# A change to a kernel

A Trainium2 kernel in Tile for eight cores. Each change is traced through the code before it is run; then its result is given, and at the end why.

## The inputs

From the reference program:

~~~python
D_MODEL = 2048
BATCH = 1
SEQ = 128
DEPTH = 2
DEC_BATCH = 1
DEC_SEQ = 512
PAST_LEN = 128
GRID_W = 64
N_DIR = 2
EPS = 1e-6
ROPE_BASE = 10000.0
GLA_HEADS = 6
GLA_DK = 64
GLA_DV = 128
GLA_WIDTH = GLA_HEADS * GLA_DV
GLA_QK_WIDTH = GLA_HEADS * GLA_DK
GLA_LORA = 16
GLA_CHUNK = 64
GLA_GATE_NORM = 16.0
GLA_LOG_DECAY_MIN = -1.0
CM_GROUPS = 4
CM_GROUP_DIM = 128
CM_WIDTH = CM_GROUPS * CM_GROUP_DIM
CM_CHUNK = 128
RW_HEADS = 12
RW_HEAD_DIM = 64
RW_WIDTH = RW_HEADS * RW_HEAD_DIM
RW_DECAY_LORA = 64
RW_ICLR_LORA = 64
RW_GN_EPS = 64e-5
MIX_WIDTH = GLA_WIDTH + CM_WIDTH + RW_WIDTH
SPLIT_SIZES = (GLA_QK_WIDTH, GLA_QK_WIDTH, GLA_WIDTH, GLA_WIDTH, GLA_LORA,
               CM_WIDTH, CM_WIDTH, CM_WIDTH,
               RW_WIDTH, RW_WIDTH, RW_WIDTH, RW_WIDTH, RW_DECAY_LORA, RW_ICLR_LORA)
IN_WIDTH = 7056
kernel_name = 'hybrid_gla_chunkmlp_rwkv7_dit_step'
_first_inputs = setup_float32
_narrow_inputs = setup_float32
~~~

The reference program's inputs, by name, type and shape, before any split over the cores:

~~~text
x_prompt: bfloat16 [1, 128, 2048]
x_sample: bfloat16 [1, 512, 2048]
state_gla: bfloat16 [1, 2, 2, 6, 64, 128]
state_rwkv: bfloat16 [1, 2, 2, 12, 64, 64]
c: bfloat16 [1, 2048]
c_ctx: bfloat16 [2048]
w_mod: bfloat16 [2, 2048, 6144]
b_mod: bfloat16 [2, 6144]
norm_w: bfloat16 [2, 2048]
w_in: bfloat16 [2, 2048, 7056]
w_out: bfloat16 [2, 2048, 2048]
gla_a2: bfloat16 [2, 2, 16, 384]
gla_a_bias: bfloat16 [2, 2, 384]
gla_norm_w: bfloat16 [2, 768]
cm_norm_w: bfloat16 [2, 512]
cm_ws: bfloat16 [2, 4, 128, 128]
cm_bs: bfloat16 [2, 4, 128]
rw_w0: bfloat16 [2, 2, 768]
rw_w2: bfloat16 [2, 2, 64, 768]
rw_a0: bfloat16 [2, 2, 768]
rw_a2: bfloat16 [2, 2, 64, 768]
rw_kk: bfloat16 [2, 768]
rw_ka: bfloat16 [2, 768]
rw_rk: bfloat16 [2, 12, 64]
rw_gn_w: bfloat16 [2, 768]
final_norm_w: bfloat16 [2048]
~~~

## The kernel

This version passes the check below. Parts that the changes do not touch are left out, as marked.

~~~python
import numpy as np
import ml_dtypes
from contextlib import ExitStack
from concourse import mybir
import concourse.bass as bass
ACT = mybir.ActivationFunctionType
ALU = mybir.AluOpType
BF = mybir.dt.bfloat16
F32 = mybir.dt.float32
I32 = mybir.dt.int32
NCORE = 8
T = 640
NT = 5
NCH = 10
C0 = float(np.exp(-0.5))
SEGS = ((0, 0, 128), (1, 128, 640))
def input_shard_spec():
    return {}
def _consts():
    p = np.arange(128)
    q = p % 64
    b = p // 64
# ... lines 23 to 46 left out
    mm = m % 64
# ... lines 48 to 72 left out
    return arr.astype(ml_dtypes.bfloat16), off
def kernel(tc, ins, outs):
    with ExitStack() as es:
        _build(es, tc, ins, outs)
def _build(es, tc, ins, outs):
    nc = tc.nc
    es.enter_context(nc.allow_low_precision(reason="bf16 data"))
    GR = [list(range(NCORE))]
# ... lines 81 to 94 left out
    def tab(vals):
        e = vals[0]
        slope = vals[1] - vals[0]
        if slope:
            e = e + slope * pid
        for j in range(1, 8):
            d = vals[j] - vals[j - 1] - slope
            if d:
                e = e + d * ((pid + (8 - j)) >> 3)
        return nc.s_assert_within(e, min(vals), max(vals), skip_runtime_bounds_check_because="a table over the 8 core indices") if not isinstance(e, int) else e
    def PB(w="R"):
        return pb.tile([128, 1024], F32, name="pb" + w)
    def PS(dt=F32):
        return psm.tile([128, 512 if dt == F32 else 1024], dt, name="pst")
    def V(t, lo, n):
        return t[:, lo:lo + n]
    mm = nc.tensor.matmul
    arr, off = _consts()
    cdram = nc.inline_tensor(arr)
    CW = arr.shape[1]
    C = cst.tile([128, CW], BF, name="C")
    CE = off["tri"][0]
    nc.sync.dma_start(out=C[:, 0:CE], in_=cdram[:, 0:CE])
    def cc_(k, lo=0, n=None):
        o, w = off[k]
        return C[:, o + lo:o + (w if n is None else lo + n)]
# ... lines 121 to 129 left out
    MK = cst.tile([128, 4], F32, name="MK")
    nc.sync.dma_start(out=MK[:], in_=mkd[bass.ds(pid, 1), :, :].rearrange("a p c -> (a p) c"))
    R = list(range(8))
# ... lines 133 to 137 left out
    prm = cst.tile([128, 128], BF, name="prm")
    nc.vector.memset(prm[:], 0.0)
    ROW = {}
    rr = [0]
    def addrow(name, n, at=None):
        if at is not None:
            rr[0] = at
        ROW[name] = rr[0]
        rr[0] += n
        return ROW[name]
    def load_wmod(l, parts, r_=None):
        v = ins["w_mod"][l].rearrange("(kt p) n -> p kt n", p=128)
        r_ = {} if r_ is None else r_
        for s in parts:
            t = wm_p.tile([128, 16, 256], BF, name="wmod")
            nc.sync.dma_start(out=t[:], in_=v[:, :, bass.ds(256 * pid + 2048 * s, 256)])
            r_[s] = t
        return r_
    def two(v):
        return v.rearrange("r (a n) -> r a n", n=64)
    def pair_rows(v, r0, n):
        w = v.rearrange("r (g n) -> r g n", n=64)
        nc.scalar.dma_start(out=prm[r0:r0 + n, :].rearrange("r (a n) -> r a n", a=2), in_=w[:, bass.ds(pid, 2, step=4), :])
# ... lines 161 to 171 left out
    xin = st.tile([128, 2, T], BF, name="rh")[:].rearrange("p a b -> p (a b)").rearrange("p (t n) -> p t n", t=NT)
# ... lines 173 to 179 left out
        for nm in ("rw_kk", "rw_ka", "rw_gn_w"):
# ... lines 181 to 194 left out
    PR = cst.tile([128, 128], F32, name="PR")
    def prm_t(lo, hi_):
        pp_ = PS(BF)
        nc.tensor.transpose(pp_[:, 0:64], prm[lo:hi_, :], ident[lo:hi_, lo:hi_])
        nc.vector.tensor_copy(PR[:, lo:hi_], pp_[:, 0:64])
    prm_t(0, 64)
    def col(name, i=0):
        r = ROW[name] + i
        return PR[:, r:r + 1]
    t4 = [0, 0, 0, 0, 1, 1, 1, 1]
    oG = [0 if c < 6 else c - 5 for c in R]
    def offs(a, second):
        return tab([a + 64 * c for c in R]), tab(second)
    WSPEC = {
# ... lines 209 to 223 left out
    WORD = ["WA", "LO", "K", "R", "V", "QK", "GV", "RG", "GG"]
    def load_win(l, names, d=None, gate=None):
        v = ins["w_in"][l].rearrange("(kt p) n -> p kt n", p=128)
        d = {} if d is None else d
        for nm in names:
            t = wp.tile([128, 16, 16 if nm == "LO" else 128], BF, name="w" + nm)
# ... lines 230 to 238 left out
    def load_wout(l, gate=None):
        t = wp.tile([128, 8, 2, 256], BF, name="wout")
        v = ins["w_out"][l]
        if gate is not None:
            gate(t)
        cs = bass.ds(256 * pid, 256)
        nc.sync.dma_start(out=t[:, 0:6, 1, :], in_=v[0:768, cs].rearrange("(s p) n -> p s n", p=128))
        nc.sync.dma_start(out=t[:, 6:8, 1, :], in_=v[768:1024, cs].rearrange("(s p) n -> p s n", p=128))
        nc.sync.dma_start(out=t[0:64, :, 0, :], in_=v[1280:1792, cs].rearrange("(s p) n -> p s n", p=64))
        nc.sync.dma_start(out=t[64:128, 0:4, 0, :], in_=v[1024:1280, cs].rearrange("(s p) n -> p s n", p=64))
        nc.sync.dma_start(out=t[64:128, 4:8, 0, :], in_=v[1792:2048, cs].rearrange("(s p) n -> p s n", p=64))
        return t
    def load_small(l, eng):
        d = {}
        W2 = wp2.tile([128, 2, 128], BF, name="W2")
        A2 = wp2.tile([128, 2, 128], BF, name="A2")
# ... lines 255 to 262 left out
        GA2 = wp2.tile([128, 2, 64], BF, name="GA2")
# ... lines 264 to 266 left out
        BSG = wp2.tile([128, 128], BF, name="BSG")
# ... lines 268 to 270 left out
        BSR = wp2.tile([128, 128], BF, name="BSR")
        eng.dma_start(out=BSR[:], in_=ins["cm_bs"][l, gR, :].to_broadcast([128, 128]))
        WS = t1p.tile([128, 2, 128], BF, name="WS")
        eng.dma_start(out=WS[:, 0, :], in_=ins["cm_ws"][l, gG, :, :].rearrange("a i j -> (a i) j"))
        eng.dma_start(out=WS[:, 1, :], in_=ins["cm_ws"][l, gR, :, :].rearrange("a i j -> (a i) j"))
        SI = t1p.tile([128, 2, 128], BF, name="SI")
# ... lines 277 to 280 left out
        SGI = wp2.tile([128, 128], BF, name="SGI")
# ... lines 282 to 286 left out
    def derive(l, d):
        WS, SI, BSG, BSR = d["WS"], d["SI"], d["BSG"], d["BSR"]
        p = PS(BF)
        WST = wp2.tile([128, 2, 128], BF, name="WST")
        for i in range(2):
            nc.tensor.transpose(p[:, i * 128:(i + 1) * 128], WS[:, i, :], ident)
        nc.any.tensor_copy(WST[:].rearrange("p a n -> p (a n)"), p[:, 0:256])
        p = PS(BF)
        for i in range(2):
            nc.tensor.transpose(p[:, i * 128:(i + 1) * 128], SI[:, i, :], ident)
        SIT = wp2.tile([128, 2, 128], BF, name="SIT")
        nc.any.tensor_copy(SIT[:].rearrange("p a n -> p (a n)"), p[:, 0:256])
        PC = wp2.tile([128, 16], F32, name="PC")
        ka = col("rw_ka", l)
        nc.vector.tensor_scalar(PC[:, 0:1], ka, 0.5, None, ALU.mult)
        nc.vector.tensor_scalar(PC[:, 1:2], ka, -0.5, 1.0, ALU.mult, ALU.add)
        for d_ in range(2):
            nc.vector.tensor_scalar(PC[:, 2 + d_:3 + d_], col("rw_a0", 2 * l + d_), 0.5, None, ALU.mult)
        nc.vector.tensor_tensor(PC[:, 4:5], col("rw_gn_w", l), MK[:, 0:1], ALU.mult)
        nc.vector.tensor_tensor(PC[:, 5:6], col("cmR", l), MK[:, 1:2], ALU.mult)
        nc.vector.tensor_tensor(PC[:, 6:7], col("gla_norm", l), MK[:, 2:3], ALU.mult)
        nc.vector.tensor_tensor(PC[:, 7:8], col("cmG", l), MK[:, 3:4], ALU.mult)
        RKB = wp2.tile([128, 128], BF, name="RKB")
        nc.vector.tensor_tensor(PC[:, 8:9], col("rw_rk", l), MK[:, 0:1], ALU.mult)
        nc.vector.tensor_scalar(RKB[:], cc_("bo"), PC[:, 8:9], None, ALU.mult)
        nc.vector.tensor_scalar(BSG[:], BSG[:], MK[:, 3:4], None, ALU.mult)
        nc.vector.tensor_scalar(BSR[:], BSR[:], MK[:, 1:2], None, ALU.mult)
        d.update(WST=WST, SIT=SIT, PC=PC, RKB=RKB)
    xT = cst.tile([128, 2, T], F32, name="xT")
# ... lines 316 to 321 left out
    sc_t = cst.tile([128, 32], F32, name="sc_t")
    nc.scalar.activation(sc_t[:], PR[:, cr:cr + 32], ACT.Tanh, scale=0.5)
    nc.vector.tensor_scalar(sc_t[:], sc_t[:], 0.5, 0.5, ALU.mult, ALU.add)
    SC = cst.tile([128, 2, 16], BF, name="SC")
    nc.vector.tensor_tensor(SC[:].rearrange("p a k -> p (a k)"), sc_t[:], PR[:, cr:cr + 32], ALU.mult)
    MOD = [cst.tile([128, 6, 2], F32, name=f"mod{l}") for l in range(2)]
    def modulation(l, wmod, parts):
        M = MOD[l]
        for s in parts:
            p = PS()
            for j in range(2):
                for kt in range(16):
                    mm(p[:, 2 * j:2 * j + 2], lhsT=wmod[s][:, kt, j * 128:(j + 1) * 128], rhs=SC[:, :, kt],
                       start=kt == 0, stop=kt == 15)
            bm = ROW["b_mod"] + 6 * l + 2 * s
            nc.vector.tensor_tensor(M[:, 2 * s:2 * s + 2, :], p[:, 0:4].rearrange("p (b c) -> p b c", c=2),
                                    PR[:, bm:bm + 2].unsqueeze(2).to_broadcast([128, 2, 2]), ALU.add)
            if s == 1:
                for j in range(2):
                    nw = col("norm_w", 2 * l + j)
                    nc.vector.tensor_scalar(M[:, 2 + j, :], M[:, 2 + j, :], 1.0, nw, ALU.add, ALU.mult)
        return M
    def rsqrt_small(ps, n, scale, eps, op=ALU.add):
        xs = tp.tile([128, 10], F32, name="rs_x")
        it = tp.tile([128, 10], I32, name="rs_i")
        y = tp.tile([128, 10], F32, name="rs_y")
        tt = tp.tile([128, 10], F32, name="rs_t")
        nc.vector.tensor_scalar(xs[:, 0:n], ps, scale, eps, ALU.mult, op)
        nc.vector.tensor_scalar(it[:, 0:n], xs[:, 0:n].bitcast(I32), 1, None, ALU.logical_shift_right)
        nc.vector.tensor_scalar(y[:, 0:n].bitcast(I32), it[:, 0:n], -1.0, float(0x5F3759DF), ALU.mult, ALU.add)
        nc.vector.tensor_scalar(xs[:, 0:n], xs[:, 0:n], -0.5, None, ALU.mult)
        for _ in range(2):
            nc.vector.tensor_tensor(tt[:, 0:n], y[:, 0:n], y[:, 0:n], ALU.mult)
            nc.vector.tensor_tensor(tt[:, 0:n], tt[:, 0:n], xs[:, 0:n], ALU.mult)
            nc.vector.scalar_tensor_tensor(y[:, 0:n], tt[:, 0:n], 1.5, y[:, 0:n], ALU.add, ALU.mult)
        return y
    def rsqrt_act(ps, n, scale, eps_ap):
        xs = tp.tile([128, 10], F32, name="rq_x")
        y = tp.tile([128, 10], F32, name="rq_y")
        nc.scalar.activation(xs[:, 0:n], ps, ACT.Sqrt, scale=scale, bias=eps_ap)
        nc.vector.reciprocal(y[:, 0:n], xs[:, 0:n])
        return y
    def stats(pieces, nh, rhs_n):
        p = PS()
        for t in range(NT):
            for i, (sq, rhs) in enumerate(pieces):
                mm(p[:, t * nh:(t + 1) * nh], lhsT=sq[:, t * 128:(t + 1) * 128], rhs=rhs,
                   start=i == 0, stop=i == len(pieces) - 1)
        return p[:, 0:NT * nh]
    def bcast(y, nh, which="R"):
        w = 128 // nh
        yb_ = tp.tile([128, 10], BF, name="ybf")
        nc.vector.tensor_copy(yb_[:, 0:NT * nh], y[:, 0:NT * nh])
        p = PB(which)
        for t in range(NT):
            for h in range(nh):
                mm(p[h * w:(h + 1) * w, t * 128:(t + 1) * 128], lhsT=yb_[:, t * nh + h:t * nh + h + 1].to_broadcast([128, w]),
                   rhs=ident, start=True, stop=True)
        return p[:, 0:T]
    def gather(dst, src, pat, tag):
        with tc.collective(replica_groups=GR, shared_outs=[dst], sems=1) as cc:
            (recv,) = cc.sems
            inc = cc.remote_dma_broadcast_einops(dst, src, remote_sem=recv, repeat=pat)
            cc.wait_inc(recv, inc, acquire=[dst])
    def rms(tag):
        sq = [sb("xsq0"), sb("xsq1")]
        for j in range(2):
            nc.scalar.activation(sq[j], xT[:, j, :], ACT.Square)
        p = stats([(sq[0], cc_("ones", 0, 1)), (sq[1], cc_("ones", 0, 1))], 1, 1)
        mine = tp.tile([128, NT], F32, name="ssm")
        every = tp.tile([128, 8, NT], F32, name="sse")
        nc.vector.tensor_copy(mine[:], p)
        gather(every[:], mine[:], "R p j -> S p R j", tag)
        tot = tp.tile([128, NT], F32, name="sst")
        nc.vector.tensor_reduce(tot[:], every[:].rearrange("p r j -> p j r"), mybir.AxisListType.X, ALU.add)
        y = rsqrt_act(tot[:], NT, 1.0 / 2048.0, EPS[:, 0:1])
        return bcast(y, 1), tot
    MT = cst.tile([128, 2, NCH, 128], BF, name="MT")
    nc.gpsimd.memset(MT[:], 0.0)
    ZB = cst.tile([128, 128], BF, name="ZB")
    nc.gpsimd.memset(ZB[:], 0.0)
    SH = cst.tile([128, 2, 80], BF, name="SH")
# ... lines 404 to 406 left out
    EPS = cst.tile([128, 2], F32, name="EPS")
    nc.gpsimd.memset(EPS[:, 0:1], 1e-6)
    nc.gpsimd.memset(EPS[:, 1:2], 64e-5)
    lnq = cst.tile([128, 1], F32, name="lnq")
    nc.gpsimd.memset(lnq[:], float(np.log(0.125)))
    def make_h(l, M, gate1=None, gate2=None):
        hT = big.tile([128, 8, 2, T], BF, name="xch")
        bc, tot = rms(f"r{l}")
        if gate1 is not None:
            gate1(tot)
        h = st.tile([128, 2, T], BF, name="OM")
        for j in range(2):
            tmp = sb("htmp", dt=F32)
            nc.vector.tensor_tensor(tmp[:], xT[:, j, :], bc, ALU.mult)
            for cd, a, b in SEGS:
                if j == 0:
                    nc.scalar.activation(h[:, j, a:b], tmp[:, a:b], ACT.Identity, scale=M[:, 2 + j, cd:cd + 1],
                                         bias=M[:, j, cd:cd + 1])
                else:
                    nc.vector.tensor_scalar(h[:, j, a:b], tmp[:, a:b], M[:, 2 + j, cd:cd + 1], M[:, j, cd:cd + 1],
                                            ALU.mult, ALU.add)
        with tc.collective(replica_groups=GR, shared_outs=[hT[:]], sems=2) as cc:
            for j in range(2):
                cc.remote_dma_broadcast_einops(hT[:, :, j, :], h[:, j, :], remote_sem=cc.sems[j], repeat="R p f -> S p R f")
            for j in range(2):
                cc.wait_inc(cc.sems[j], 16, acquire=[hT[:, :, j, :]])
        if gate2 is not None:
            gate2(h)
        return hT
    KTO = list(range(0, 16, 2)) + list(range(1, 16, 2))
    def gproj(hT, w, n, which):
        p = PB(which)
        for i, kt in enumerate(KTO):
            for a, b in ((0, 512), (512, T)):
                mm(p[0:n, a:b], lhsT=w[:, kt, 0:n], rhs=hT[:, kt // 2, kt % 2, a:b], start=i == 0, stop=i == 15)
            if i % 4 == 3:
                yield
        return p[0:n, 0:T]
    def shp(t, shape):
        if len(shape) == 2:
            return t[:]
        if len(shape) == 3:
            return t[:].rearrange("p (a b) -> p a b", a=shape[1])
        return t[:].rearrange("p (a b c) -> p a b c", a=shape[1], b=shape[2])
    def sb(name, shape=(128, T), dt=BF):
        if dt == F32:
            return shp(rf.tile([128, T], F32, name="rf"), shape)
        return shp(roR.tile([128, T], BF, name="roR"), shape)
    def sg(name, shape=(128, T)):
        return shp(roG.tile([128, T], BF, name="roG"), shape)
    def sk(name, shape=(128, T), dt=BF):
        return st.tile(list(shape), dt, name=name)
    def acp(out, in_):
        nc.scalar.activation(out, in_, ACT.Copy)
    def vcp(out, in_):
        nc.vector.tensor_copy(out, in_)
    ps_ = [slice(0, 64), slice(64, 128)]
    tri = [cc_("tri", 256 * d, 256) for d in range(2)]
    def silu_gate(p, tg, g, o):
        nc.scalar.activation(tg, p, ACT.Tanh, scale=0.5)
        nc.scalar.activation(g, p, ACT.Copy, scale=0.5)
        nc.vector.scalar_tensor_tensor(o, tg, 1.0, g, ALU.add, ALU.mult)
    def cm(vT, sqs, wst, bs, nw, rows, vcols, vt, out, u):
        p = PS(BF)
        for t in range(NT):
            nc.tensor.transpose(p[:, t * 128:(t + 1) * 128], vT[:, t * 128:(t + 1) * 128], ident)
        y = rsqrt_small(stats(sqs, 1, 1), NT, 1.0 / 128.0, 1e-6)
        nc.vector.tensor_tensor(vt, p[:, 0:T].rearrange("p (t n) -> p t n", n=128),
                                y[:, 0:NT].unsqueeze(2).to_broadcast([128, NT, 128]), ALU.mult)
        yield
        p = PB("G")
        for t in range(NT):
            mm(p[rows, t * 128:(t + 1) * 128], lhsT=vt[:, t, vcols], rhs=wst, start=True, stop=True)
        nc.vector.scalar_tensor_tensor(out[rows, :].rearrange("p (t n) -> p t n", n=128),
                                       p[rows, 0:T].rearrange("p (t n) -> p t n", n=128), nw[rows, :],
                                       bs[rows, :].unsqueeze(1).to_broadcast([bs[rows, :].shape[0], NT, 128]),
                                       ALU.mult, ALU.add)
        nc.vector.tensor_tensor(out[rows, :], out[rows, :], u[rows, :], ALU.mult)
        yield
    hi = slice(64, 128)
    def layer(l, hT, W, S, M, wout, wm, wm_next, S_next):
        PC = S["PC"]
        OMT = sk("OM", (128, 2, T))
        OM = [OMT[:, 0, :], OMT[:, 1, :]]
        SM = sk("SM", (128, 256))
        k, r, v, kkn, bon, rg = sk("k"), sk("r"), sk("v"), sk("kkn"), sk("bon"), sk("rg")
        ALS = sk("ALS", (128, 2, T))
        box = {}
        def run(g):
            while True:
                try:
                    next(g)
                except StopIteration as e:
                    return e.value
        def glgen():
            p = yield from gproj(hT, W["QK"], 128, "G")
            yield
            qk = sk("qk")
            acp(qk[:], p)
            p = PB("G")
            for t in range(NT):
                mm(p[:, t * 128:(t + 1) * 128], lhsT=ALS[0:17, 1, t * 128:(t + 1) * 128],
                   rhs=S["GA2"][0:17].rearrange("p d n -> p (d n)"), start=True, stop=True)
            yield
            ez = sg("ez")
            nc.scalar.activation(ez[:], p[:, 0:T], ACT.Exp, scale=-1.0)
            nc.scalar.activation(ez[:], ez[:], ACT.Ln, bias=1.0)
            la = sg("la", (128, NT, 128))
            nc.vector.tensor_scalar(la.rearrange("p t n -> p (t n)"), ez[:], -1.0 / 16.0, -1.0, ALU.mult, ALU.max)
            yield
            p = yield from gproj(hT, W["GV"], 128, "G")
            yield
            gv = sk("gv")
            acp(gv[:], p)
            VG = sg("VG", (128, NT, 128))
            p = PB("G")
            for t in range(NT):
                for d in range(2):
                    mm(p[ps_[d], t * 128:(t + 1) * 128], lhsT=la[:, t, d * 64:(d + 1) * 64], rhs=tri[d][:, 0:128],
                       start=True, stop=True)
            yield
            eb, enb = sg("eb"), sg("enb")
            eg = sk("eg", (128, NCH), F32)
            pv = p[:, 0:T].rearrange("p (c i) -> p c i", i=64)
            for d in range(2):
                nc.scalar.activation(eg[ps_[d], :], pv[ps_[d], :, 63 if d == 0 else 0], ACT.Exp)
            nc.scalar.activation(eb[:], p[:, 0:T], ACT.Exp, bias=lnq[:])
            nc.scalar.activation(enb[:], p[:, 0:T], ACT.Exp, scale=-1.0)
            p = PS(BF)
            for t in range(NT):
                nc.tensor.transpose(p[:, t * 128:(t + 1) * 128], gv[:, t * 128:(t + 1) * 128], ident)
            vcp(VG.rearrange("p t n -> p (t n)"), p[:, 0:T])
            yield
            qkt = []
            for e_, r_, ex in (("eq", "rq", eb), ("ek", "rk_", enb)):
                t1, t2 = sg("rt1"), sg("rt2")
                p = PB("G")
                for a, b in ((0, 512), (512, T)):
                    mm(p[:, a:b], lhsT=cc_(e_), rhs=qk[:, a:b], start=True, stop=True)
                nc.vector.tensor_tensor(t1[:], p[:, 0:T], cc_("cos"), ALU.mult)
                yield
                p = PB("G")
                for a, b in ((0, 512), (512, T)):
                    mm(p[:, a:b], lhsT=cc_(r_), rhs=qk[:, a:b], start=True, stop=True)
                nc.vector.tensor_tensor(t2[:], p[:, 0:T], cc_("sin"), ALU.mult)
                nc.gpsimd.tensor_tensor(t1[:], t1[:], t2[:], ALU.add)
                nc.gpsimd.tensor_tensor(t1[:], t1[:], ex[:], ALU.mult)
                qkt.append(t1)
                yield
            qt, kg = qkt
            p = yield from gproj(hT, W["RG"], 128, "G")
            yield
            silu_gate(p, sg("rgt"), sg("rgg"), rg[:])
            yield
            p = yield from gproj(hT, W["GG"], 128, "G")
            yield
            gg = sk("gg")
            silu_gate(p, sg("ggt"), sg("ggg"), gg[:])
            yield
            modulation(l, wm, (2,))
            yield
            if wm_next is not None:
                modulation(l + 1, wm_next, (0,))
                yield
            AGm = sg("AGm", (128, 2, NT, 64))
            for d in range(2):
                p = PS()
                for t in range(NT):
                    for q in range(2):
                        cs = slice(t * 128 + q * 64, t * 128 + q * 64 + 64)
                        mm(p[ps_[q], t * 64:(t + 1) * 64], lhsT=kg[ps_[d], cs], rhs=qt[ps_[d], cs], start=True, stop=True)
                nc.vector.tensor_tensor(AGm[:, d], p[:, 0:320].rearrange("p (t n) -> p t n", n=64),
                                        cc_("mask", 320 * d + 64, 64).unsqueeze(1).to_broadcast([128, NT, 64]), ALU.mult)
                yield
            KTT = sg("KTT", (128, NT, 128))
            p = PS(BF)
            for t in range(NT):
                nc.tensor.transpose(p[:, t * 128:(t + 1) * 128], kg[:, t * 128:(t + 1) * 128], ident)
            acp(KTT.rearrange("p t n -> p (t n)"), p[:, 0:T])
            yield
            NG = sk("NG", (128, NCH, 128))
            for q in range(2):
                for t in range(NT):
                    c = 2 * t + q
                    p = PS()
                    mm(p[:, 0:128], lhsT=KTT[ps_[q], t, :], rhs=VG[ps_[q], t, :], start=True, stop=True)
                    nc.scalar.activation(NG[:, c, :], p[:, 0:128], ACT.Copy, scale=eg[:, c:c + 1])
                    if t % 2:
                        yield
            SG = sk("SG", (128, NCH, 128))
            for d in range(2):
                for first, n in ((0, 2), (2, 8)):
# ... lines 599 to 605 left out
                    for i, c in enumerate(order):
# ... lines 607 to 612 left out
                        nc.vector.scalar_tensor_tensor(dst, SG[ps_[d], c, :], eg[ps_[d], c:c + 1], NG[ps_[d], c, :],
                                                       ALU.mult, ALU.add)
                    yield
            og, osq = sg("og"), sg("osq")
            for q in range(2):
                p = PS()
                for t in range(NT):
                    c = 2 * t + q
                    cs = slice(c * 64, c * 64 + 64)
                    po = p[:, t * 64:(t + 1) * 64]
                    mm(po, lhsT=SG[:, c, :], rhs=qt[:, cs], start=True, stop=False)
                    for d in range(2):
                        mm(po, lhsT=VG[ps_[q], t, :], rhs=AGm[ps_[q], d, t, :], start=False, stop=d == 1)
                pv = p[:, 0:320].rearrange("p (t n) -> p t n", n=64)
                vcp(og.rearrange("p (t q n) -> p t q n", q=2, n=64)[:, :, q, :], pv)
                nc.scalar.activation(osq.rearrange("p (t q n) -> p t q n", q=2, n=64)[:, :, q, :], pv, ACT.Square)
                yield
            y = rsqrt_small(stats([(osq, cc_("ones", 0, 1))], 1, 1), NT, 1.0 / 128.0, 1e-6)
            on = sg("on")
            nc.vector.scalar_tensor_tensor(on[:], og[:], PC[:, 6:7], bcast(y, 1, "G"), ALU.mult, ALU.mult)
            yield
            sqv = sg("cms")
            nc.gpsimd.tensor_tensor(sqv[:], qk[:], qk[:], ALU.mult)
            yield
            cmg = sg("cmo")
            yield from cm(qk, [(sqv, cc_("ones", 0, 1))], S["WST"][:, 0, :], S["BSG"], PC[:, 7:8], slice(0, 128),
                          slice(0, 128), sg("cmvt", (128, NT, 128)), cmg, gv)
            nc.vector.tensor_tensor(on[:], on[:], cmg[:], ALU.add)
            nc.vector.tensor_tensor(OM[1], on[:], gg[:], ALU.mult)
            OT = big.tile([128, 8, 2, T], BF, name="xch")
            box["OT"] = OT
            gather(OT[:, :, 1, :], OM[1], "R p f -> S p R f", f"og{l}")
            yield
            sq1, sq2 = sg("cms1"), sg("cms2")
            nc.vector.tensor_tensor(sq1[hi, :], k[hi, :], k[hi, :], ALU.mult)
            nc.vector.tensor_tensor(sq2[hi, :], v[hi, :], v[hi, :], ALU.mult)
            yield
            cmo = sg("cmo2")
            yield from cm(k, [(sq1[hi, :], cc_("ones", 0, 1)[hi, :]), (sq2[hi, :], cc_("ones", 0, 1)[hi, :])],
                          S["WST"][:, 1, :], S["BSR"], PC[:, 5:6], hi, hi, sg("cmvt", (128, NT, 128)), cmo, r)
            box["cmo"] = cmo
            yield
            if wm_next is not None:
                modulation(l + 1, wm_next, (1,))
                yield
                derive(l + 1, S_next)
        gen = glgen()
        def fill(n=1):
            for _ in range(n):
                try:
                    next(gen)
                except StopIteration:
                    return False
            return True
        hs8 = sk("rh", (128, 2, T))[:].rearrange("p a f -> p (a f)").rearrange("p (r a f) -> p r a f", r=8, a=2)
        for j in range(2):
            vcp(hs8[:, :, j, :], hT[:, :, j, bass.ds(80 * pid, 80)])
        with tc.manual_schedule(engines={mybir.EngineType.PE}):
            pw = PS()
            gk, gr = gproj(hT, W["K"], 128, "G"), gproj(hT, W["R"], 128, "R")
            for _ in range(2):
                next(gk)
            def wa(j):
                for kt in range(j, 16, 2):
                    mm(pw[:, 0:80], lhsT=W["WA"][:, kt, :], rhs=hs8[:, kt // 2, kt % 2, :], start=kt == 0, stop=kt == 15)
            wa(0)
            for _ in range(2):
                next(gr)
            wa(1)
            for i, kt in enumerate(KTO):
                mm(pw[0:16, 128:208], lhsT=W["LO"][:, kt, :], rhs=hs8[:, kt // 2, kt % 2, :], start=i == 0, stop=i == 15)
            p = run(gk)
            pr = run(gr)
        nc.scalar.activation(SH[0:64, 0, :], pw[0:64, 0:80], ACT.Tanh)
        vcp(SH[64:128, 1, :], pw[64:128, 0:80])
        vcp(SH[0:16, 1, :], pw[0:16, 128:208])
        gather(ALS[:].rearrange("p a (r f) -> p a r f", r=8), SH[:], "R p a f -> S p a R f", f"sh{l}")
        acp(k[:], p)
        sqk = sb("sqk")
        nc.scalar.activation(sqk[:], p, ACT.Square, scale=col("rw_kk", l))
        nc.vector.tensor_scalar(kkn[:], p, col("rw_kk", l), None, ALU.mult)
        def w2(d):
            p = PB()
            for t in range(NT):
                mm(p[:, t * 128:(t + 1) * 128], lhsT=ALS[0:65, 0, t * 128:(t + 1) * 128], rhs=S["W2"][0:65, d, :],
                   start=True, stop=True)
            tw = sb("tw", dt=F32)
            nc.scalar.activation(tw[:], p[:, 0:T], ACT.Tanh, scale=0.5)
            lw = sb("lw", (128, NT, 128))
            nc.vector.tensor_scalar(lw.rearrange("p t n -> p (t n)"), tw[:], -0.5 * C0, -0.5 * C0, ALU.mult, ALU.add)
            return lw
        def a2(d):
            p = PB()
            for a, b in ((0, 512), (512, T)):
                mm(p[:, a:b], lhsT=S["A2"][64:128, d, :], rhs=ALS[64:128, 1, a:b], start=True, stop=True)
            ti = sb("ti")
            nc.scalar.activation(ti[:], p[:, 0:T], ACT.Tanh, scale=0.5, bias=PC[:, 2 + d:3 + d])
            kf = sb("kf")
            nc.vector.tensor_scalar(kf[:], ti[:], PC[:, 0:1], PC[:, 1:2], ALU.mult, ALU.add)
            nc.vector.tensor_scalar(ti[:], ti[:], -0.5, -0.5, ALU.mult, ALU.add)
            nc.vector.tensor_tensor(kf[:], k[:], kf[:], ALU.mult)
            return ti, kf
        acp(r[:], pr)
        pr = run(gproj(hT, W["V"], 128, "G"))
        LW = [w2(0)]
        IK = [a2(0)]
        y = rsqrt_small(stats([(sqk, cc_("ones2"))], 2, 2), 10, 1.0, 1e-24, ALU.max)
        acp(v[:], pr)
        nc.vector.tensor_tensor(kkn[:], kkn[:], bcast(y, 2), ALU.mult)
        fill(4)
        VT = sk("VT", (128, NT, 128))
        p = PS(BF)
        for t in range(NT):
            nc.tensor.transpose(p[:, t * 128:(t + 1) * 128], v[:, t * 128:(t + 1) * 128], ident)
        acp(VT[:].rearrange("p t n -> p (t n)"), p[:, 0:T])
        AR, BT, KT, EE = [], [], [], []
        ARA = sk("ar", (128, 2, 2, T))
        for d in range(2):
            ti, kd = IK[d]
            lw = LW[d]
            nc.vector.tensor_tensor(ti[:], kkn[:], ti[:], ALU.mult)
            pi = PB()
            for t in range(NT):
                mm(pi[:, t * 128:(t + 1) * 128], lhsT=lw[:, t, :], rhs=tri[d][:, 0:128], start=True, stop=True)
            eL, eN, eP = sb("eL"), sb("eN"), sb("eP")
            ee = sk(f"ee{d}", (128, NCH), F32)
            e0 = 63 if d == 0 else 0
            nc.scalar.activation(eN[:], pi[:, 0:T], ACT.Exp, scale=-1.0)
            nc.scalar.activation(eL[:], pi[:, 0:T], ACT.Exp)
            nc.scalar.activation(ee[:], pi[:, 0:T].rearrange("p (c i) -> p c i", i=64)[:, :, e0], ACT.Exp)
            fill(3)
            pe = PB()
            for t in range(NT):
                mm(pe[:, t * 128:(t + 1) * 128], lhsT=lw[:, t, :], rhs=tri[d][:, 128:256], start=True, stop=True)
            nc.scalar.activation(eP[:], pe[:, 0:T], ACT.Exp)
            ar = ARA[:, d]
            nc.vector.tensor_tensor(ti[:], ti[:], eN[:], ALU.mult)
            kt_ = sb("kt")
            nc.vector.tensor_tensor(kt_[:], kd[:], eN[:], ALU.mult)
            nc.vector.tensor_tensor(ar[:, 1, :], r[:], eL[:], ALU.mult)
            nc.vector.tensor_tensor(ar[:, 0, :], kkn[:], eP[:], ALU.mult)
            AR.append(ar); BT.append(ti); KT.append(kt_); EE.append(ee)
            fill(3)
            if d == 0:
                LW.append(w2(1))
                fill(2)
                IK.append(a2(1))
                fill(2)
        ks = IK[0][1]
        nc.gpsimd.tensor_tensor(ks[:], ks[:], IK[1][1][:], ALU.add)
        nc.gpsimd.tensor_tensor(ks[:], r[:], ks[:], ALU.mult)
        MA = [sk(f"ma{t}", (128, 2, 2, 320)) for t in range(NT)]
        X = [sk(f"x{t}", (128, 4, 128)) for t in range(NT)]
        TOK = [sk(f"tok{t}", (128, 2, 2, 128)) for t in range(NT)]
        TTs = [sk(f"tt{t}", (128, 4, 64)) for t in range(NT)]
        QNs = [sk(f"qn{t}", (128, 4, 2, 64)) for t in range(NT)]
        rh = sk("rh", (128, 2, T))
        def stA(t):
            ts = slice(t * 128, (t + 1) * 128)
            x, tok, ma = X[t], TOK[t], MA[t]
            for d in range(2):
                for h in range(2):
                    hs = ps_[h]
                    p = PS()
                    for q in range(2):
                        c0 = t * 128 + q * 64
                        cs = slice(c0, c0 + 64)
                        po = p[ps_[q], :]
                        mm(po[:, 0:128].rearrange("p (a n) -> p a n", a=2), lhsT=BT[d][hs, cs], rhs=AR[d][hs, :, cs],
                           start=True, stop=True)
                        mm(po[:, 128:256].rearrange("p (a n) -> p a n", a=2), lhsT=KT[d][hs, cs], rhs=AR[d][hs, :, cs],
                           start=True, stop=True)
                        mm(po[:, 256:320], lhsT=AR[d][hs, 0, cs], rhs=BT[d][hs, cs], start=True, stop=True)
                    nc.vector.tensor_tensor(ma[:, d, h, :], p[:, 0:320], cc_("mask", 320 * d, 320), ALU.mult)
                p = PS(BF)
                nc.tensor.transpose(p[:, 0:128], AR[d][:, 0, ts], ident)
                nc.tensor.transpose(p[:, 128:256], BT[d][:, ts], ident)
                nc.tensor.transpose(p[:, 256:384], KT[d][:, ts], ident)
                acp(x[:, 2 * d:2 * d + 2, 0:64], p[:, 0:128].rearrange("p (h n) -> p h n", h=2))
                acp(tok[:, d].rearrange("p a n -> p (a n)"), p[:, 128:384])
            mav = ma[:].rearrange("p d h n -> p (d h) n")
            nc.gpsimd.tensor_tensor(TTs[t][:], mav[:, :, 0:64], cc_("id2").unsqueeze(1).to_broadcast([128, 4, 64]), ALU.add)
        def stV(t):
            p = PS()
            for d in range(2):
                for h in range(2):
                    u = d * 2 + h
                    for q in range(2):
                        mm(p[ps_[q], u * 64:(u + 1) * 64], lhsT=MA[t][ps_[q], d, h, 128:192],
                           rhs=VT[ps_[q], t, h * 64:(h + 1) * 64], start=True, stop=True)
            acp(X[t][:, :, 64:128], p[:, 0:256].rearrange("p (u n) -> p u n", u=4))
        def stR(t, i):
            if i == 1:
                mav = MA[t][:].rearrange("p d h n -> p (d h) n")
                Q = [[mav[ps_[q], u, 256:320] for u in range(4)] for q in range(2)]
                QT = [[mav[ps_[q], u, 0:64] for u in range(4)] for q in range(2)]
            else:
                Q = [[QNs[t][ps_[q], u, 0, :] for u in range(4)] for q in range(2)]
                QT = [[QNs[t][ps_[q], u, 1, :] for u in range(4)] for q in range(2)]
            if i > 1:
                p2 = PS()
                for u in range(4):
                    for q in range(2):
                        mm(p2[ps_[q], u * 64:(u + 1) * 64], lhsT=Q[q][u], rhs=TTs[t][ps_[q], u, :], start=True, stop=True)
            if i < 6:
                p = PS()
                pv = p[:, 0:512].rearrange("p (u a n) -> p u a n", u=4, a=2)
                for u in range(4):
                    for q in range(2):
                        mm(pv[ps_[q], u, 0, :], lhsT=QT[q][u], rhs=Q[q][u], start=True, stop=True)
                        if i < 5:
                            mm(pv[ps_[q], u, 1, :], lhsT=Q[q][u], rhs=QT[q][u], start=True, stop=True)
                if i < 5:
                    acp(QNs[t][:].rearrange("p u a n -> p (u a n)"), p[:, 0:512])
                else:
                    acp(QNs[t][:, :, 0, :], pv[:, :, 0, :])
            if i > 1:
                tt = TTs[t][:].rearrange("p u n -> p (u n)")
                nc.vector.tensor_tensor(tt, p2[:, 0:256], tt, ALU.add)
        def stX(t):
            p = PS()
            for u in range(4):
                for q in range(2):
                    mm(p[ps_[q], u * 128:(u + 1) * 128], lhsT=TTs[t][ps_[q], u, :], rhs=X[t][ps_[q], u, :], start=True, stop=True)
            acp(X[t][:].rearrange("p u n -> p (u n)"), p[:, 0:512])
        def stM(t):
            p = PB("R")
            pv = p[:].rearrange("p (q a d n) -> p q a d n", q=2, a=4, d=2)
            for q in range(2):
                for d in range(2):
                    for h in range(2):
                        u = 2 * d + h
                        mm(pv[ps_[h], q, 0, d, :], lhsT=X[t][ps_[q], u, 0:64], rhs=MA[t][ps_[q], d, h, 64:128], start=True, stop=True)
                        mm(pv[ps_[h], q, 1, d, :], lhsT=X[t][ps_[q], u, 0:64], rhs=TOK[t][ps_[q], d, 0, h * 64:(h + 1) * 64],
                           start=True, stop=True)
            ts = slice(t * 128, t * 128 + 128)
            for d in range(2):
                nc.vector.tensor_tensor(rh[:, d, ts].rearrange("p (q n) -> p q n", q=2), pv[:, :, 0, d, :],
                                        AR[d][:, 1, ts].rearrange("p (q n) -> p q n", q=2), ALU.add)
            for h in range(2):
                nc.vector.tensor_tensor(MT[ps_[h], :, 2 * t:2 * t + 2, h * 64:(h + 1) * 64].rearrange("p d q n -> p q d n"),
                                        pv[ps_[h], :, 1], cc_("id2")[ps_[h], :].unsqueeze(1).unsqueeze(1).to_broadcast([64, 2, 2, 64]),
                                        ALU.add)
        torder = [0, 1, 4, 2, 3]
        stages = [stA, stV] + [(lambda t, i=i: stR(t, i)) for i in range(1, 7)] + [stX, stM]
        for s_ in range(NT + len(stages) - 1):
            for j in range(NT):
                g = s_ - j
                if 0 <= g < len(stages):
                    stages[g](torder[j])
                    fill(1)
        p = PB()
        for a, b in ((0, 512), (512, T)):
            mm(p[:, a:b], lhsT=S["RKB"][:], rhs=ks[:, a:b], start=True, stop=True)
        nc.vector.tensor_tensor(bon[:], v[:], p[:, 0:T], ALU.mult)
        ypt = PB("R")
        yp = [ypt[:, 0:512], ypt[:, 512:1024]]
        for q in range(2):
            mm(yp[q][:, 0:320], lhsT=ZB[:], rhs=cc_("cos", 0, 320), start=True, stop=False)
            for t in range(NT):
                for d in range(2):
                    for h in range(2):
                        ph = yp[q][ps_[h], t * 64:(t + 1) * 64]
                        mm(ph, lhsT=X[t][ps_[q], 2 * d + h, 64:128], rhs=MA[t][ps_[q], d, h, 64:128], start=False, stop=False)
                        mm(ph, lhsT=VT[ps_[q], t, h * 64:(h + 1) * 64], rhs=MA[t][ps_[q], d, h, 192:256],
                           start=False, stop=False)
        def inter(c):
            cs = slice(c * 64, c * 64 + 64)
            for d in range(2):
                mm(yp[c % 2][:, (c // 2) * 64:(c // 2) * 64 + 64], lhsT=SS[:, d, c, :], rhs=rh[:, d, cs],
                   start=False, stop=d == 1 and c < 2)
        SS = sk("SS", (128, 2, NCH, 128))
        SF = sk("SF", (128, 2, 128))
        for d in range(2):
            for first, n in ((0, 2), (2, 8)):
                order = list(range(first, first + n))
# ... lines 889 to 894 left out
        def sstep(d, c, dst):
            t, q = c // 2, c % 2
            p = PS()
            mm(p[:, 0:128], lhsT=ZB[:], rhs=ZB[:], start=True, stop=False)
            for h in range(2):
                po = p[ps_[h], h * 64:(h + 1) * 64]
                mm(po, lhsT=TOK[t][ps_[q], d, 0, h * 64:(h + 1) * 64], rhs=X[t][ps_[q], 2 * d + h, 64:128],
                   start=False, stop=False)
                mm(po, lhsT=TOK[t][ps_[q], d, 1, h * 64:(h + 1) * 64], rhs=VT[ps_[q], t, h * 64:(h + 1) * 64],
                   start=False, stop=False)
            mm(p[:, 0:128], lhsT=MT[:, d, c, :], rhs=SS[:, d, c, :], start=False, stop=True)
            nc.vector.tensor_scalar(dst, p[:, 0:128], EE[d][:, c:c + 1], None, ALU.mult)
        for d in range(2):
# ... lines 908 to 913 left out
        for i in range(7):
# ... lines 915 to 918 left out
            if i >= 3:
                for c in ([5, 6] if i == 3 else [8 - i, 3 + i]):
                    if c >= 2 and c <= 9 and c not in done:
                        done.add(c)
                        inter(c)
        for c in range(10):
            if c not in done:
                inter(c)
        dum = tp.tile([128, 1], F32, name="dum")
        nc.scalar.activation(dum[:], EE[0][:, 0:1], ACT.Sqrt)
        p = PS(BF)
        for d in range(2):
            nc.tensor.transpose(p[:, d * 128:(d + 1) * 128], SF[:, d, :], ident)
        for h in range(2):
            acp(SM[ps_[h], 0:128].rearrange("p (d n) -> p d n", d=2),
                p[ps_[h], 0:256].rearrange("p (d n) -> p d n", d=2)[:, :, h * 64:(h + 1) * 64])
        while fill(1):
            pass
        nc.gpsimd.tensor_tensor(bon[hi, :], bon[hi, :], box["cmo"][hi, :], ALU.add)
        yb = sb("yb")
        for q in range(2):
            (acp if q else vcp)(yb.rearrange("p (t q n) -> p t q n", q=2, n=64)[:, :, q, :],
                                yp[q][:, 0:320].rearrange("p (t n) -> p t n", n=64))
        yc, ysq = sb("yc"), sb("ysq")
        pc = [PS(), PS()]
        for e in range(2):
            mm(pc[e][:, 0:320], lhsT=cc_("cent"), rhs=yb[:, 320 * e:320 * e + 320], start=True, stop=True)
        for e in range(2):
            vcp(yc[:, 320 * e:320 * e + 320], pc[e][:, 0:320])
            nc.scalar.activation(ysq[:, 320 * (1 - e):320 * (1 - e) + 320], pc[1 - e][:, 0:320], ACT.Square)
        y = rsqrt_act(stats([(ysq, cc_("ones2"))], 2, 2), 10, 1.0 / 64.0, EPS[:, 1:2])
        yn = sb("yn")
        nc.vector.scalar_tensor_tensor(yn[:], yc[:], PC[:, 4:5], bcast(y, 2), ALU.mult, ALU.mult)
        nc.vector.tensor_tensor(yn[:], yn[:], bon[:], ALU.add)
        nc.vector.tensor_tensor(OM[0], yn[:], rg[:], ALU.mult)
        OT = box["OT"]
        gather(OT[:, :, 0, :], OM[0], "R p f -> S p R f", f"or{l}")
        SA = sk("ar", (128, 2, 2, T))[:].rearrange("p a b c -> p (a b c)")[:, 0:2048].rearrange("p (r n) -> p r n", r=8)
        gather(SA, SM[:], "R p n -> S p R n", f"s{l}")
        for d in range(2):
            nc.sync.dma_start(out=outs[3][0, l, d, 0:8].rearrange("h v k -> v h k"), in_=SA[0:64, :, d * 64:(d + 1) * 64])
            nc.sync.dma_start(out=outs[3][0, l, d, 8:12].rearrange("h v k -> v h k"), in_=SA[64:128, 4:8, d * 64:(d + 1) * 64])
            nc.sync.dma_start(out=outs[2][0, l, d].rearrange("h k v -> k h v"), in_=SA[ps_[d], 0:6, 128:256])
        pp = [PB("R"), PB("G")]
        for sl, j in ((1, 0), (1, 1), (0, 0), (0, 1)):
            for kt in range(8):
# ... lines 965 to 974 left out
    def gate1(t):
        vcp(C[0:1, CE:CE + 1], t[0:1, 0:1])
        nc.sync.dma_start(out=C[:, CE:CW], in_=cdram[:, CE:CW])
        load_win(0, WORD[:2], win0)
    def gate2(h):
        load_win(0, WORD[2:], win0, lambda t: vcp(t[0:1, 0, 0:128:64], h[0:1, 1, T - 2:T]) if t.shape[2] > 16 else None)
        late["wout0"] = load_wout(0)
        load_wmod(0, (2,), wmod0)
        load_wmod(1, (0,), wmod1)
        late["S1"] = load_small(1, nc.sync)
        load_wmod(1, (1,), wmod1)
        late["win1"] = load_win(1, WORD)
        load_wmod(1, (2,), wmod1)
# ... lines 988 to 991 left out
    def gate3(h):
        late["wout1"] = load_wout(1, lambda t: vcp(t[:, :, :, 0], h[:, 1, T - 16:T].rearrange("p (a b) -> p a b", a=8)))
# ... lines 994 to 1005 left out
    YA = big.tile([128, 8, NT, 256], BF, name="xch")
# ... lines 1007 to 1011 left out
~~~

## The check

Each version is built for the chip and then run in the instruction-level simulator with its race detector on. The run must end, and the outputs must be finite and agree with the reference within bounds. A version can fail by a data race, a semaphore race, a deadlock, NaN or inf, wrong values, a read of memory that it has not written, or a refusal by the build. The simulator fills memory that was never written with NaN and refuses most reads of bytes that still belong to an earlier tile. Tile gives a tile its slot at its first write; tiles of one tag take their slots in the order in which the code first writes them, while other ready work may be reordered; a deadlock over slots is found when the kernel is built. The race detector takes semaphore waits and drains, with what follows from them, as order. Queue order serves between TensorE's matmuls and transposes, except in the row-tile case below; on another engine it does not order a compute instruction's write after an earlier compute instruction's read, whatever the distance. It also counts as data races, when nothing orders them, two engines on one PSUM bank and 32-partition quadrant, reads included; two matmuls from different row tiles of one tiling mode into one bank and quadrant; and two Pool instructions in which different Q7 cores both read or both write the same 16 partitions, the cores being counted from each operand's start partition. A wait on an engine's compute instruction covers its earlier compute instructions. Most reads of SBUF or PSUM bytes last written under another tensor's name are refused, padding included.

## Change 1, to the kernel above

~~~diff
--- before.py
+++ after.py
@@ -434,12 +434,19 @@
             gate2(h)
         return hT
     KTO = list(range(0, 16, 2)) + list(range(1, 16, 2))
-    def gproj(hT, w, n, which):
+    def after(ins, anchor):
+        if anchor:
+            tc.add_manual_dep(ins.ins, anchor[-1].ins.name,
+                              mybir.DependencyInfo(mybir.DependencyClass.NoSync, mybir.DependencyReason.DATA),
+                              reason="spread over the solve")
+    def gproj(hT, w, n, which, step=4, anchor=()):
         p = PB(which)
         for i, kt in enumerate(KTO):
             for a, b in ((0, 512), (512, T)):
-                mm(p[0:n, a:b], lhsT=w[:, kt, 0:n], rhs=hT[:, kt // 2, kt % 2, a:b], start=i == 0, stop=i == 15)
-            if i % 4 == 3:
+                m_ = mm(p[0:n, a:b], lhsT=w[:, kt, 0:n], rhs=hT[:, kt // 2, kt % 2, a:b], start=i == 0, stop=i == 15)
+                if i % step == 0 and a == 0:
+                    after(m_, anchor)
+            if i % step == step - 1:
                 yield
         return p[0:n, 0:T]
     def shp(t, shape):
@@ -554,15 +561,6 @@
                 qkt.append(t1)
                 yield
             qt, kg = qkt
-            p = yield from gproj(hT, W["RG"], 128, "G")
-            yield
-            silu_gate(p, sg("rgt"), sg("rgg"), rg[:])
-            yield
-            p = yield from gproj(hT, W["GG"], 128, "G")
-            yield
-            gg = sk("gg")
-            silu_gate(p, sg("ggt"), sg("ggg"), gg[:])
-            yield
             modulation(l, wm, (2,))
             yield
             if wm_next is not None:
@@ -656,7 +654,15 @@
                 modulation(l + 1, wm_next, (1,))
                 yield
                 derive(l + 1, S_next)
+        gg = sk("gg")
+        anchor = []
+        def rgen():
+            for nm, o in (("GG", gg), ("RG", rg)):
+                p = yield from gproj(hT, W[nm], 128, "R", 2, anchor)
+                yield
+                silu_gate(p, sb("sgt"), sb("sgg"), o[:])
         gen = glgen()
+        rgn = rgen()
         def fill(n=1):
             for _ in range(n):
                 try:
@@ -813,15 +819,16 @@
                 p2 = PS()
                 for u in range(4):
                     for q in range(2):
-                        mm(p2[ps_[q], u * 64:(u + 1) * 64], lhsT=Q[q][u], rhs=TTs[t][ps_[q], u, :], start=True, stop=True)
+                        m_ = mm(p2[ps_[q], u * 64:(u + 1) * 64], lhsT=Q[q][u], rhs=TTs[t][ps_[q], u, :], start=True, stop=True)
             if i < 6:
                 p = PS()
                 pv = p[:, 0:512].rearrange("p (u a n) -> p u a n", u=4, a=2)
                 for u in range(4):
                     for q in range(2):
-                        mm(pv[ps_[q], u, 0, :], lhsT=QT[q][u], rhs=Q[q][u], start=True, stop=True)
+                        m_ = mm(pv[ps_[q], u, 0, :], lhsT=QT[q][u], rhs=Q[q][u], start=True, stop=True)
                         if i < 5:
                             mm(pv[ps_[q], u, 1, :], lhsT=Q[q][u], rhs=QT[q][u], start=True, stop=True)
+                anchor.append(m_)
                 if i < 5:
                     acp(QNs[t][:].rearrange("p u a n -> p (u a n)"), p[:, 0:512])
                 else:
@@ -836,31 +843,34 @@
                     mm(p[ps_[q], u * 128:(u + 1) * 128], lhsT=TTs[t][ps_[q], u, :], rhs=X[t][ps_[q], u, :], start=True, stop=True)
             acp(X[t][:].rearrange("p u n -> p (u n)"), p[:, 0:512])
         def stM(t):
-            p = PB("R")
-            pv = p[:].rearrange("p (q a d n) -> p q a d n", q=2, a=4, d=2)
             for q in range(2):
+                p = PS()
+                pv = p[:, 0:256].rearrange("p (a d n) -> p a d n", a=2, d=2)
                 for d in range(2):
                     for h in range(2):
                         u = 2 * d + h
-                        mm(pv[ps_[h], q, 0, d, :], lhsT=X[t][ps_[q], u, 0:64], rhs=MA[t][ps_[q], d, h, 64:128], start=True, stop=True)
-                        mm(pv[ps_[h], q, 1, d, :], lhsT=X[t][ps_[q], u, 0:64], rhs=TOK[t][ps_[q], d, 0, h * 64:(h + 1) * 64],
+                        mm(pv[ps_[h], 0, d, :], lhsT=X[t][ps_[q], u, 0:64], rhs=MA[t][ps_[q], d, h, 64:128], start=True, stop=True)
+                        mm(pv[ps_[h], 1, d, :], lhsT=X[t][ps_[q], u, 0:64], rhs=TOK[t][ps_[q], d, 0, h * 64:(h + 1) * 64],
                            start=True, stop=True)
-            ts = slice(t * 128, t * 128 + 128)
-            for d in range(2):
-                nc.vector.tensor_tensor(rh[:, d, ts].rearrange("p (q n) -> p q n", q=2), pv[:, :, 0, d, :],
-                                        AR[d][:, 1, ts].rearrange("p (q n) -> p q n", q=2), ALU.add)
-            for h in range(2):
-                nc.vector.tensor_tensor(MT[ps_[h], :, 2 * t:2 * t + 2, h * 64:(h + 1) * 64].rearrange("p d q n -> p q d n"),
-                                        pv[ps_[h], :, 1], cc_("id2")[ps_[h], :].unsqueeze(1).unsqueeze(1).to_broadcast([64, 2, 2, 64]),
-                                        ALU.add)
+                c = 2 * t + q
+                cs = slice(c * 64, c * 64 + 64)
+                nc.vector.tensor_tensor(rh[:, :, cs], pv[:, 0], ARA[:, :, 1, cs], ALU.add)
+                for h in range(2):
+                    nc.vector.tensor_tensor(MT[ps_[h], :, c, h * 64:(h + 1) * 64], pv[ps_[h], 1],
+                                            cc_("id2")[ps_[h], :].unsqueeze(1).to_broadcast([64, 2, 64]), ALU.add)
         torder = [0, 1, 4, 2, 3]
         stages = [stA, stV] + [(lambda t, i=i: stR(t, i)) for i in range(1, 7)] + [stX, stM]
+        nst = 0
         for s_ in range(NT + len(stages) - 1):
             for j in range(NT):
                 g = s_ - j
                 if 0 <= g < len(stages):
                     stages[g](torder[j])
+                    nst += 1
+                    if nst >= 14 and nst % 2 == 0:
+                        next(rgn, None)
                     fill(1)
+        run(rgn)
         p = PB()
         for a, b in ((0, 512), (512, T)):
             mm(p[:, a:b], lhsT=S["RKB"][:], rhs=ks[:, a:b], start=True, stop=True)
~~~

### Trace

1. The hunks in order.
 - `after` and `gproj`: adds `after` (a NoSync edge on a TensorE matmul), with parameters `step` and `anchor`. With the default `step=4` the yields are unchanged.
 - `glgen`: the RG and GG projections go, with their `silu_gate` calls, the tile line `gg = sk("gg")` and 12 yields.
 - `rgen`: new. It projects GG, then RG, into a two-bank `PB("R")`, gates through `sb` tiles of tag `roR`, and writes `gg` and `rg`. `gg` is now created in `layer`.
 - `stR`: `m_` is kept, and `anchor.append(m_)` runs when `i < 6`.
 - `stM`: the `PB("R")` tile becomes one `PS()` bank per `q`, with new slices of `rh`, `ARA` and `MT`.
 - Stage loop: `nst` counts stage calls, `next(rgn, None)` runs at even counts from 14, and `run(rgn)` follows the loop.

2. Is `anchor` filled when `after` first reads it? Stages run as `g = s_ - j`. s_=0 makes one call, s_=1 makes two, and s_=2 opens with `stR(t, 1)` as call 4, which appends. The first `next(rgn, None)` is at call 14. At `i == 1` the `p2` loop is skipped, but the `i < 6` loop sets `m_` before the append. The edge names an older matmul on the same engine, in line with trace order. Nothing fails here.

3. `stM`, shapes. `p[:, 0:256]` viewed as (a=2, d=2, n=64) makes `pv[:, 0]` a [128, 2, 64] operand. `ARA[:, :, 1, cs]` is [128, 2, 64] and `rh[:, :, cs]` is [128, 2, 64]. `AR[d]` is `ARA[:, d]`, so the bytes are the same ones under the same name. `MT[ps_[h], :, c, ...]` is [64, 2, 64], as are `pv[ps_[h], 1]` and the broadcast `id2`. Each vector instruction has one PSUM input.

4. `stM`, banks. Could two row tiles meet in one bank? Operands start at `ps_[q]`, so `q` is the row tile and `h` the column tile. Each `q` has its own `PS()` tile of 512 fp32, which is one bank. Inside it only the column half changes, on different quadrants. The PSUM page of the Trainium skill allows different column tiles in one bank; it is different row tiles that collide. All eight matmuls of a bank use `start=True, stop=True` on disjoint regions, so nothing is accumulated across them. That closes the conflict question.

5. `PB("R")` in `rgen`. The GG tile is open from call 14 until its gate, and the RG tile follows. `stM`, the one stage that used `PB("R")`, no longer takes it. `bcast(y, 1, "G")` and `cm` use "G". The next "R" users, the RKB product and `ypt`, are written after `run(rgn)`. Both operands of the gate's `scalar_tensor_tensor` are SBUF tiles, and ScalarE reads the PSUM. No cycle shows.

6. The `roR` tiles `sgt` and `sgg` come after the last `stA`, while `ks` is still to be read by the RKB product. The pool's `bufs` stands in lines left out, so whether space is tight there cannot be formed.

7. Who writes `gg` before its first read? The reader is still in `glgen`: `nc.vector.tensor_tensor(OM[1], on[:], gg[:], ALU.mult)`. Its writer is now `silu_gate(p, sb("sgt"), sb("sgg"), o[:])` in `rgen`. These are two generators driven by separate calls, so their calls must be counted.

8. Yields of the new `glgen` before that reader, for l=0:
 - QK: 4 + 1 = 5; after `qk` and the GA2 product 6; after `la` 7.
 - GV: 4 + 1, giving 12; after the `tri` product 13; after VG 14.
 - Rotary loop: 2 × 2, giving 18.
 - `modulation(l, wm, (2,))` 19, `modulation(l + 1, ...)` 20.
 - AGm 2, giving 22; KTT 23; NG 2 × 2, giving 27.
 - SG: the printed yield once per `(d, segment)`, 4, giving 31.
 - `og` 2, giving 33; `on` 34; `sqv` 35; `cm` 2, giving 37.
 The reader therefore runs in the 38th `next(gen)`, or the 37th when `wm_next` is None.

9. Calls of `fill` before the stage loop: `fill(4)`; for d=0, 3 + 3 + 2 + 2 = 10; for d=1, 3 + 3 = 6. The sum is 20. Each stage call then adds `fill(1)`. The 38th advance falls at `nst` = 18, the 37th at `nst` = 17.

10. Calls of `rgn`: with `step=2` the GG projection yields at i = 1, 3, ..., 15, eight times, then the bare `yield` is the ninth. `silu_gate` into `gg` runs in the 10th `next(rgn, None)`. The calls fall at `nst` = 14, 16, 18, ..., so the 10th is at `nst` = 32.
 - First trip, nst=14: i=0,1 of GG.
 - nst=18: i=4,5 of GG, then `fill(1)` traces the reader of `gg`.
 - nst=32: the first write of `gg`.
 - Last trip, nst=50: the 19th `next`, finishing the RG gate.

11. Could the scheduler put that write first? Dependencies come from accesses in trace order. When `OM[1]` is computed at `nst` 18, the new `gg` tile has had no write at all, so there is no read-after-write to wait for. The later gate would be ordered as a write after this read. In the old code the `gg` lines stood earlier inside the same generator, so the order was fixed. That link went with the removed block.

12. Could lines 599-605 or 607-612 shift the count? The reader would need 14 more yields to move from advance 38 to 52, the `fill(1)` of `nst` 32. The segment's own yield is already printed, so the verdict rests on the printed yields.

13. `rg`: its reader, `nc.vector.tensor_tensor(OM[0], yn[:], rg[:], ALU.mult)`, stands after `run(rgn)`, so its writer precedes it. Only `gg` is affected.

14. Weighing: the banks, shapes, anchors and `rg` hold. The read of `gg` comes 14 stage calls before its first write, already in layer 0 and on every schedule. The bytes there belong to no written tile, so the forecast is a read of memory never written. The build stopping at a tile without a slot is the next likeliest form, and NaN carried on through `OM[1]` comes after that.

Verdict before the run: it reads memory that it has not written, or goes out of bounds (chance of passing: 5 in 100).

### Result

The version read memory that it had not written, or went out of bounds.

~~~text
concourse.bass_interp.WorkerFailure: Worker process crashed during simulation: 1 (exit code 1), 2 (exit code 1), 3 (exit code 1), 4 (exit code 1), 5 (exit code 1), 6 (exit code 1), 7 (exit code 1), 8 (exit code 1)
Worker 1 raised RuntimeError: Attempt to read data for sbuf tensor gg_480 (id: 87) accessed memory that's uninitialized
(The other workers' errors are in this exception's `raised`, and on stderr.)
~~~

## Trying a fix

Steps 7 to 11 found it: `gg_480`, reported by worker 1, is the tile that `OM[1]` reads at `nst` 18, while `rgen` first writes it at `nst` 32. The repair must hold that reader until the GG gate is traced, keeping the projections spread over the solve.

~~~diff
--- before.py
+++ after.py
@@ -637,4 +637,6 @@
                           slice(0, 128), sg("cmvt", (128, NT, 128)), cmg, gv)
             nc.vector.tensor_tensor(on[:], on[:], cmg[:], ALU.add)
+            while "GG" not in box:
+                yield
             nc.vector.tensor_tensor(OM[1], on[:], gg[:], ALU.mult)
             OT = big.tile([128, 8, 2, T], BF, name="xch")
@@ -662,4 +664,5 @@
                 yield
                 silu_gate(p, sb("sgt"), sb("sgg"), o[:])
+                box[nm] = o
         gen = glgen()
         rgn = rgen()
~~~

The loop before `OM[1]` yields until `rgen` has recorded GG, so the gate's write precedes the read in both layers. `run(rgn)` stands before `while fill(1)`, so the wait ends. Only `glgen` takes `roG` tiles, so `on` held longer blocks no other generator. After `nst` 32, eighteen stage calls remain for its few steps. The `roR` count is left out, and a hidden race is possible, but both look unlikely. Chance of passing: 85 in 100.

The patched version passed the check.

The run confirms that holding the reader until the gate is recorded passes; it was not run on a chip. The patch cures the fault and leaves GG and RG spread over the solve. It gives up `glgen` progress: in layer 0, by the printed yields, the fill at `nst` 18 traces only the add of `cmg` into `on`, those at `nst` 19 to 31 trace nothing, and the gather of `OM[1]` is traced later. Starting `rgen` earlier, or giving it more calls, would be another place to mend.

## Why change 1 failed

The deciding rule comes from the code and the message: Tile orders accesses as they are traced, so the write must be traced before the read. Before the change both lines stood in `glgen`, write first.

The order would be wrong on a chip too (not run there): the multiply would use bytes that the gate has not written, and `OM[1]` is gathered to all cores.

The trace in hindsight. The forecast was right, and for the real cause. Steps 7 to 11 decided it, and the counts in steps 8 to 10 hold when recounted.

Step 12 could not see the lines left out in the SG loop and rested on the printed yields; the failing run shows that those lines do not add enough yields to save the read. Step 6 left the `roR` space open; the failing run reached simulation, so the build found no slot deadlock, and the patched version passed with the same `sgt` and `sgg` tiles. Step 14's alternative, a refusal at build, did not occur. No second fault showed once the reader was held.

To carry over. When a producer is moved out of one Python generator into another, count the advances of both up to the first read and the first write, because Tile orders only accesses in the order in which the code traces them.
